# A change to a kernel

A Trainium2 kernel in raw Bass for eight cores. Each change is traced through the code before it is run; then its result is given, and at the end why.

## The inputs

From the reference program:

~~~python
D_MODEL = 1024
BATCH = 1
SEQ = 512
DEPTH = 1
N_ATTN_HEADS = 8
HEAD_DIM = 64
ATTN_WIDTH = N_ATTN_HEADS * HEAD_DIM
MOBA_BLOCK = 256
MOBA_TOPK = 3
MOBA_Q_BLOCK = 64
N_SGU_GROUPS = 8
SGU_GROUP_DIM = 64
SGU_WIDTH = N_SGU_GROUPS * SGU_GROUP_DIM
SGU_CHUNK = 128
D_FF = 2816
CONV_WIDTH = 3
N_MOD = 6
EPS = 1e-6
IN_WIDTH = 3 * ATTN_WIDTH + 2 * SGU_WIDTH + 2 * D_MODEL
kernel_name = 'hybrid_moba_gmlp_convffn_adaln'
_drawn_inputs = setup_inputs
def setup_inputs(seed: int = 0) -> dict:
    key = jax.random.key(seed)
    ks = jax.random.split(key, 18)
    def nrm(k, shape, scale):
        return jax.random.normal(k, shape, jnp.float32) * scale
    L = DEPTH
    return {
        'x': nrm(ks[0], (BATCH, SEQ, D_MODEL), 1.0),
        'c': nrm(ks[1], (BATCH, D_MODEL), 1.0),
        'w_mod': nrm(ks[2], (L, D_MODEL, N_MOD * D_MODEL), 0.5 * D_MODEL ** -0.5),
        'b_mod': nrm(ks[3], (L, N_MOD * D_MODEL), 0.02),
        'g_mix': 1.0 + nrm(ks[4], (L, D_MODEL), 0.05),
        'w_in': nrm(ks[5], (L, D_MODEL, IN_WIDTH), D_MODEL ** -0.5),
        'g_sgu': 1.0 + nrm(ks[6], (L, SGU_WIDTH), 0.05),
        'w_sgu_s': nrm(ks[7], (L, N_SGU_GROUPS, SGU_CHUNK, SGU_CHUNK), SGU_CHUNK ** -0.5),
        'b_sgu_s': 1.0 + nrm(ks[8], (L, N_SGU_GROUPS, SGU_CHUNK), 0.1),
        'w_attn_br': nrm(ks[9], (L, ATTN_WIDTH, D_MODEL), ATTN_WIDTH ** -0.5),
        'w_sgu_br': nrm(ks[10], (L, SGU_WIDTH, D_MODEL), SGU_WIDTH ** -0.5),
        'w_out': nrm(ks[11], (L, D_MODEL, D_MODEL), D_MODEL ** -0.5),
        'g_ffn': 1.0 + nrm(ks[12], (L, D_MODEL), 0.05),
        'w_up': nrm(ks[13], (L, D_MODEL, 2 * D_FF), D_MODEL ** -0.5),
        'w_conv': nrm(ks[14], (L, CONV_WIDTH, 2 * D_FF), CONV_WIDTH ** -0.5),
        'b_conv': nrm(ks[15], (L, 2 * D_FF), 0.02),
        'w_down': nrm(ks[16], (L, D_FF, D_MODEL), D_FF ** -0.5),
        'g_final': 1.0 + nrm(ks[17], (D_MODEL,), 0.05),
    }
def setup_inputs(seed=0):
    import zlib
    import numpy as np
    out = dict(_drawn_inputs(seed))
    spreads = {}
    factors = {'b_mod': 2.904,
     'g_mix': 6.102,
     'g_sgu': 8.0,
     'b_sgu_s': 5.113,
     'g_ffn': 4.069,
     'b_conv': 8.0}
    for name, (base, spread) in spreads.items():
        noise = np.random.default_rng([zlib.crc32(name.encode()), seed]).standard_normal(out[name].shape)
        drawn = base * np.exp(spread * noise) if base else spread * noise
        out[name] = jnp.asarray(drawn.astype(out[name].dtype))
    for name, factor in factors.items():
        out[name] = (out[name] * factor).astype(out[name].dtype)
    return out
~~~

## The kernel

This version passes the check below. Parts that the changes do not touch are left out, as marked.

~~~python
from contextlib import ExitStack
import concourse.bass as bass
from concourse import mybir
P = 128
CORES = 8
D_MODEL, SEQ, HEADS, HEAD_DIM = 1024, 512, 8, 64
WIDTH = HEADS * HEAD_DIM
GROUPS, CHUNK = 8, 128
D_FF = 2816
EPS = 1e-6
KC = D_MODEL // P
WC = WIDTH // P
FC = D_FF // P
TT = SEQ // P
OWN = SEQ // CORES
HALO = 2
ROWS = OWN + HALO
WINDOW = CHUNK + OWN
FIRST = WINDOW - ROWS
LATER = WINDOW - P
N = 512
MASKED = -3.0e38
TILE = 2 * N
BLOCKS = TILE // P
T_KV = 0
T_Q = T_KV + KC
T_VS = T_Q + WC
T_U = T_VS + KC // 2
T_GATES = T_U + WC
T_BRANCH = T_GATES + 2 * KC
T_OUT = T_BRANCH + 2 * KC // 2
T_UP = T_OUT + KC
UP_GROUPS = FC // 2
BEHIND = 2
UP_AT = [T_UP + 4 * g + 2 * max(0, g - BEHIND) for g in range(UP_GROUPS)]
DOWN_AT = [UP_AT[g + BEHIND] + 4 if g + BEHIND < UP_GROUPS else UP_AT[-1] + 6 + 2 * (g + BEHIND - UP_GROUPS)
           for g in range(UP_GROUPS)]
TILES = T_UP + 3 * FC
PAIR = 2
SLOTS = 16
UNDER_WAY = 5
SHIFT_M, SCALE_M, GATE_M, SHIFT_F, SCALE_F, GATE_F = (KC * n for n in range(6))
MODS = [at + k for k in range(KC) for at in (SCALE_M, SHIFT_M)]
MODS += [at + k for at in (GATE_M, SCALE_F, SHIFT_F, GATE_F) for k in range(KC)]
STREAM = []
late = iter(range(2 * KC, 6 * KC))
def more(*what, mods=0):
    STREAM.extend([*what, *(("mod", next(late)) for _ in range(mods))])
for k in range(KC):
    more(("mod", 2 * k), ("mod", 2 * k + 1), ("tile", T_KV + k), mods=2 * (k >= 2))
for t in range(T_Q, T_GATES):
    more(("tile", t), mods=(t - T_Q) % 3 == 2)
for t in range(T_GATES, T_BRANCH):
    more(("tile", t), mods=(t - T_GATES) % 2)
more(*(("tile", t) for t in range(T_BRANCH, T_UP)))
for g in range(UP_GROUPS):
    more(*(("tile", t) for t in range(UP_AT[g], UP_AT[g] + 4)), mods=2 * (g < 4))
    if g >= BEHIND:
        more(("tile", DOWN_AT[g - BEHIND]), ("tile", DOWN_AT[g - BEHIND] + 1))
more(*(("tile", t) for t in range(DOWN_AT[-BEHIND], TILES)))
assert len(STREAM) == TILES + len(MODS) and len(MODS) == 6 * KC and len(STREAM) % PAIR == 0
PLACE = {what: n for n, what in enumerate(STREAM)}
UP_BANKS = (0, 1, 6, 7)
OUT_BANKS = (2, 3, 7)
DOWN_BANK, OWN_BANK, GATE_BANK, GAIN_BANK = 2, 3, 4, 5
LAST = 2
LAST_BANKS = (GATE_BANK, GAIN_BANK, 0)
PARTS = [slice(0, N // 2), slice(N // 2, 3 * N // 4), slice(3 * N // 4, N)]
HALVES = [slice(n * N // 2, (n + 1) * N // 2) for n in range(2)]
C_BMOD = 0
C_GMIX = C_BMOD + 6 * KC
C_GFFN = C_GMIX + KC
C_WCONV = C_GFFN + KC
C_BCONV = C_WCONV + 3 * 2 * FC
C_GSGU = C_BCONV + 2 * FC
C_GFINAL = C_GSGU + WC
C_KEEP = C_GFINAL + KC
C_ROW = C_KEEP + 1
N_COLS = C_ROW + 1
F32 = mybir.dt.float32
ALU = mybir.AluOpType
ACT = mybir.ActivationFunctionType
def decoder_slice(nc, xT, cols_in, c_in, stream, w_near, w_far, few_in, out):
    with ExitStack() as ctx:
        def sem(name):
            return ctx.enter_context(nc.semaphore(name))
        def sb(name, shape):
            return ctx.enter_context(nc.sbuf_tensor(name, shape, F32))
        ring = sb("ring", [P, SLOTS, PAIR * TILE])
        h = sb("h", [P, KC, SEQ])
        kT = sb("kT", [P, WC, SEQ])
        v = sb("v", [P, TT, WIDTH])
        vs = sb("vs", [P, 2, WIDTH])
        vs_squares = sb("vs_squares", [P, 2, WIDTH])
        spatial = sb("spatial", [P, 2, GROUPS + 1, ROWS])
        few = sb("few", [2, WC * ROWS + SEQ])
        half_of = sb("half_of", [2, P])
        bias = sb("bias", [P, WC, ROWS])
        mask = sb("mask", [ROWS, SEQ])
        c_act = sb("c_act", [P, D_MODEL])
        cols = sb("cols", [P, N_COLS])
        mod_sum = sb("mod_sum", [P, 6 * KC])
        mod = sb("mod", [P, 6 * KC])
        gain = sb("gain", [P, 2, KC])
        ident = sb("ident", [P, P])
        ones = sb("ones", [P, P])
        eps = sb("eps", [P, 1])
        small = sb("small", [P, 24])
        rstd = sb("rstd", [P, SEQ])
        own = sb("own", [P, KC, ROWS])
        own_squares = sb("own_squares", [P, KC, ROWS])
        own_rstd = sb("own_rstd", [P, 1, ROWS])
        qT = sb("qT", [P, WC, ROWS])
        u = sb("u", [P, WC, ROWS])
        mixed = sb("mixed", [P, WC, ROWS])
        gates = sb("gates", [P, 2 * KC, ROWS])
        probs = sb("probs", [ROWS, 2, SEQ])
        probsT = sb("probsT", [P, 2, TT, ROWS])
        attn = sb("attn", [P, WC, ROWS])
        merged = sb("merged", [P, KC, ROWS])
        h2 = sb("h2", [P, KC, ROWS])
        conv = sb("conv", [P, 3, 4, OWN])
        glu = sb("glu", [P, FC, OWN])
        pair = sb("pair", [P, P])
        bank = [ctx.enter_context(nc.psum_tensor(f"bank{n}", [P, N], F32)) for n in range(8)]
        def square(k):
            return (kT, v)[k // WC][:, k % WC]
        def turned(b):
            return bank[b][:, :WC * ROWS].rearrange("p (c r) -> p c r", r=ROWS)
        def out_bank(c):
            return bank[OUT_BANKS[c % 3]][:, :ROWS]
        diagonal = kT.rearrange("p c (n q) -> p (c n) q", q=P)
        own_tok, gate_tok, gain_tok, final = (v[:, n] for n in range(4))
        scaled = kT[:, 0]
        cols_landed = sem("cols_landed")
        c_landed = sem("c_landed")
        x_landed = [sem(f"x_landed{n}") for n in range(4)]
        sgu_landed = sem("sgu_landed")
        few_landed = sem("few_landed")
        few_spread = sem("few_spread")
        mask_built = sem("mask_built")
        bias_saved = sem("bias_saved")
        half_built = sem("half_built")
        landed = [sem(f"landed{n}") for n in range(SLOTS)]
        last_landed = [sem(f"last_landed{n}") for n in range(1 + len(PARTS))]
        out_landed = sem("out_landed")
        consts_built = sem("consts_built")
        dve_order = sem("dve_order")
        tile_done = sem("tile_done")
        mod_used = sem("mod_used")
        c_spread = sem("c_spread")
        c_ready = sem("c_ready")
        own_saved = sem("own_saved")
        squared = sem("squared")
        summed_four = sem("summed_four")
        squares_summed = sem("squares_summed")
        root_ready = sem("root_ready")
        normed = sem("normed")
        mod_ready = sem("mod_ready")
        h_ready = sem("h_ready")
        kv_done = sem("kv_done")
        k_ready = sem("k_ready")
        v_ready = sem("v_ready")
        qT_ready = sem("qT_ready")
        vs_ready = sem("vs_ready")
        vs_mean_ready = sem("vs_mean_ready")
        vs_root_ready = sem("vs_root_ready")
        vs_normed = sem("vs_normed")
        spatial_masked = sem("spatial_masked")
        u_ready = sem("u_ready")
        spatial_done = sem("spatial_done")
        gated = sem("gated")
        scores_done = sem("scores_done")
# ... lines 174 to 189 left out
        conv_begun = sem("conv_begun")
        conv_done = sem("conv_done")
        silu_done = sem("silu_done")
        glu_ready = sem("glu_ready")
        down_in = sem("down_in")
        pair_built = sem("pair_built")
        diagonal_ready = sem("diagonal_ready")
        spread_done = sem("spread_done")
        spread_saved = sem("spread_saved")
        summed_but_last = sem("summed_but_last")
        last_done = sem("last_done")
        rstd_ready = sem("rstd_ready")
        out_ready = [sem(f"out_ready{n}") for n in range(2)]
        def wait_landed(engine, what):
            entry = PLACE[what] // PAIR
            engine.wait_ge(landed[entry % SLOTS], 16 * (entry // SLOTS + 1))
        def wait_tiles(engine, t):
            engine.wait_ge(tile_done, t)
        def lies_at(what):
            place = PLACE[what]
            return ring[:, place // PAIR % SLOTS, place % PAIR * TILE:(place % PAIR + 1) * TILE]
        def tile_at(t):
            return lies_at(("tile", t))
        block = ctx.enter_context(nc.Block())
        @block.sync
        def _(sp):
            def load_x(n):
                chunks = slice(n * KC // 4, (n + 1) * KC // 4)
                sp.dma_start(h[:, chunks], xT[n]).then_inc(x_landed[n], 16)
            def load(entry):
                if entry >= SLOTS:
                    for of, m in STREAM[(entry - SLOTS) * PAIR:(entry - SLOTS + 1) * PAIR]:
                        sp.wait_ge(mod_used if of == "mod" else tile_done, m + 1)
                if entry >= UNDER_WAY:
                    sp.wait_ge(landed[(entry - UNDER_WAY) % SLOTS], 16 * ((entry - UNDER_WAY) // SLOTS + 1))
                slot = entry % SLOTS
                if entry < len(STREAM) // PAIR - 1:
                    sp.dma_start(ring[:, slot], stream[:, entry]).then_inc(landed[slot], 16)
                else:
                    for n, part in enumerate((slice(0, TILE), *(slice(TILE + 2 * p.start, TILE + 2 * p.stop) for p in PARTS))):
                        sp.dma_start(ring[:, slot, part], stream[:, entry, part]).then_inc(last_landed[n], 16)
            sp.dma_start(c_act[:1], c_in).then_inc(c_landed, 16)
            for n in range(4):
                load_x(n)
            sp.dma_start(cols[:], cols_in).then_inc(cols_landed, 16)
            for entry in range(len(STREAM) // PAIR):
                if entry == PLACE["tile", T_Q] // PAIR:
                    sp.dma_start(spatial[:, 0], w_near).then_inc(sgu_landed, 16)
                    sp.dma_start(spatial[:LATER, 1], w_far).then_inc(sgu_landed, 16)
                    sp.dma_start(few[:], few_in).then_inc(few_landed, 16)
                load(entry)
            for n in range(2):
                sp.wait_ge(out_ready[n], 1)
                sp.dma_start(out[:, HALVES[n]], final[:, HALVES[n]]).then_inc(out_landed, 16)
            sp.wait_ge(out_landed, 32)
        @block.gpsimd
        def _(pool):
            pool.memset(eps[:], EPS).then_inc(consts_built, 1)
            pool.memset(ones[:], 1.0).then_inc(consts_built, 1)
            pool.wait_ge(consts_built, 2)
            pool.affine_select(out=ident[:], in_=ones[:], compare_op=ALU.is_equal, fill=0.0, base=0,
                               pattern=[[-1, P]], channel_multiplier=1).then_inc(consts_built, 1)
            for n in range(4):
                pool.wait_ge(x_landed[n], 16)
            pool.tensor_copy(own[:], h[:, :, FIRST:WINDOW]).then_inc(own_saved, 1)
            pool.wait_ge(consts_built, 3)
            for n, source in enumerate((ident, pair)):
                if n:
                    pool.wait_ge(pair_built, n)
                pool.affine_select(out=pair[:], in_=source[:], compare_op=ALU.not_equal, fill=1.0, base=OWN * (1 - 2 * n),
                                   pattern=[[-1, P]], channel_multiplier=1).then_inc(pair_built, 1)
            halves_at = dict(pattern=[[1, P]], fill=0.0, compare_op=ALU.is_ge)
            pool.affine_select(out=half_of[:], in_=ones[:2], base=0, channel_multiplier=-(P // 2), **halves_at).then_inc(half_built, 1)
            pool.wait_ge(half_built, 1)
            halves_at = dict(pattern=[[-1, P]], fill=0.0, compare_op=ALU.is_ge)
            pool.affine_select(out=half_of[:], in_=half_of[:], base=P // 2 - 1, channel_multiplier=P // 2, **halves_at) \
                .then_inc(half_built, 1)
            pool.wait_ge(cols_landed, 16)
            for of, (source, at) in enumerate(((cols, C_GFINAL), (mod, GATE_F))):
                pool.wait_ge(mod_ready, KC + 2 + of)
                for c in range(KC):
                    pool.tensor_scalar(diagonal[:, of * KC + c], ident[:], source[:, at + c:at + c + 1], None, ALU.mult) \
                        .then_inc(diagonal_ready, 1)
        @block.scalar
        def _(act):
            for k in range(0, KC, 2):
                act.wait_ge(x_landed[k // 2], 16)
                act.activation(square(k), h[:, k], ACT.Square).then_inc(squared, 1)
                if k >= WC:
                    n = (k - WC) // 2
                    act.wait_ge(c_spread, n + 1)
                    act.activation(c_act[:, n * N:(n + 1) * N], bank[1 + n][:], ACT.Silu).then_inc(c_ready, 1)
            act.wait_ge(squares_summed, 1)
            act.wait_ge(consts_built, 1)
            act.activation(rstd[:], bank[0][:], ACT.Sqrt, scale=1.0 / D_MODEL, bias=eps[:]).then_inc(root_ready, 1)
            for k in range(KC):
                act.wait_ge(normed, k + 1)
                act.wait_ge(mod_ready, k + 1)
                act.activation(h[:, k], h[:, k], ACT.Identity, scale=gain[:, 0, k:k + 1],
                               bias=mod[:, SHIFT_M + k:SHIFT_M + k + 1]).then_inc(h_ready, 1)
            for c in range(WC):
                act.wait_ge(kv_done, c + 1)
                act.copy(kT[:, c], bank[c][:]).then_inc(k_ready, 1)
            act.wait_ge(few_spread, 2)
            act.copy(bias[:], turned(1)).then_inc(bias_saved, 1)
            wait_tiles(act, T_VS)
            act.activation(qT[:], turned(2), ACT.Copy, scale=HEAD_DIM ** -0.5).then_inc(qT_ready, 1)
            wait_tiles(act, T_U)
            act.activation(vs[:, 0], bank[4][:], ACT.Gelu_apprx_tanh).then_inc(vs_ready, 1)
            act.activation(vs[:LATER, 1], bank[5][:LATER], ACT.Gelu_apprx_tanh).then_inc(vs_ready, 1)
            wait_tiles(act, T_GATES)
            act.activation(u[:], turned(6), ACT.Gelu_apprx_tanh).then_inc(u_ready, 1)
            act.wait_ge(vs_mean_ready, 1)
            act.activation(small[:, 4:6], small[:, 2:4], ACT.Sqrt).then_inc(vs_root_ready, 1)
            for i in range(1 + WC):
                if i:
                    for e in range(2):
                        act.wait_ge(probs_turned, 2 * (i - 1) + e + 1)
                        if i > 1:
                            act.wait_ge(heads_done, i - 1)
                        act.copy(probsT[:, e], turned(2 + e)).then_inc(probsT_ready, 1)
                    wait_tiles(act, T_GATES + WC * i)
                    act.activation(gates[:, (i - 1) * WC:i * WC], turned(4 + (i - 1) % 2), ACT.Tanh, scale=0.5) \
                        .then_inc(gate_ready, 1)
                if i < WC:
                    for e in range(2):
                        act.wait_ge(scores_masked, 2 * i + e + 1)
                        act.activation(probs[:, e], probs[:, e], ACT.Exp, scale=-1.0, bias=small[:ROWS, 8 + e:9 + e],
                                       accum_out=small[:ROWS, 10 + e:11 + e]).then_inc(exp_done, 1)
            act.wait_ge(heads_done, WC)
            act.copy(attn[:], turned(7)).then_inc(attn_ready, 1)
            def load_root():
                act.activation(small[:1, 19:20], eps[:1], ACT.Sqrt)
            load_root()
            for c in range(KC):
                act.wait_ge(mixed_in, c + 1)
                act.activation(own_squares[:, c], own[:, c], ACT.Square).then_inc(own_squared, 1)
            act.wait_ge(own_summed, 1)
            act.activation(own_rstd[:, 0], bank[5][:, :ROWS], ACT.Sqrt, scale=1.0 / D_MODEL, bias=eps[:]) \
                .then_inc(own_root_ready, 1)
            act.wait_ge(own_scaled, 2)
            act.wait_ge(mod_ready, KC + 2)
            for k in range(WC, KC):
                act.activation(h2[:, k], h2[:, k], ACT.Identity, scale=gain[:, 1, k:k + 1],
                               bias=mod[:, SHIFT_F + k:SHIFT_F + k + 1]).then_inc(h2_begun, 1)
            def begin_conv(g):
                wait_tiles(act, UP_AT[g] + 4)
                if g >= 3:
                    act.wait_ge(glu_ready, g - 2)
                for j in range(4):
                    at = 2 * g + j % 2 + j // 2 * FC
                    act.activation(conv[:, g % 3, j], turned(UP_BANKS[g % 4])[:, j, HALO:], ACT.Identity,
                                   scale=cols[:, C_WCONV + 2 * 2 * FC + at:C_WCONV + 2 * 2 * FC + at + 1],
                                   bias=cols[:, C_BCONV + at:C_BCONV + at + 1]).then_inc(conv_begun, 1)
            def silu(g):
                act.wait_ge(conv_done, g + 1)
                act.activation(conv[:, g % 3, :2], conv[:, g % 3, :2], ACT.Silu).then_inc(silu_done, 1)
            for g in range(UP_GROUPS + 1):
                if g < UP_GROUPS - 1:
# ... lines 349 to 353 left out
                for at, spread, to, b in ((5, KC, own_tok, OWN_BANK), (6, KC, gain_tok, GAIN_BANK), (9, 2 * KC, gate_tok, GATE_BANK)):
                    if g == at:
                        act.wait_ge(spread_done, spread)
                        act.copy(to, bank[b][:]).then_inc(spread_saved, 1)
            load_root()
            for n, part in enumerate(PARTS):
                act.wait_ge(down_in, n + 1)
                act.activation(vs_squares[:, 0, part], final[:, part], ACT.Square, accum_out=small[:, 12 + n:13 + n]) \
                    .then_inc(own_squared, 1)
            act.wait_ge(own_summed, 2)
            act.activation(small[:, 16:17], bank[OWN_BANK][:, :1], ACT.Sqrt, scale=1.0 / D_MODEL, bias=eps[:]) \
                .then_inc(own_root_ready, 1)
            act.wait_ge(rstd_ready, 1)
            act.activation(final[:, HALVES[1]], scaled[:, HALVES[1]], ACT.Copy, scale=small[:, 15:16]).then_inc(out_ready[1], 1)
        @block.vector
        def _(dve):
            order = [0]
            def then(ins):
                order[0] += 1
                ins.then_inc(dve_order, 1)
                dve.wait_ge(dve_order, order[0])
            summed = [0]
            def sum_mods(count):
                for i in range(summed[0], summed[0] + count):
                    wait_landed(dve, ("mod", i))
                    w = lies_at(("mod", i))
                    dve.tensor_tensor_reduce(w, w, c_act[:], 1.0, 0.0, ALU.mult, ALU.add, mod_sum[:, MODS[i]:MODS[i] + 1]) \
                        .then_inc(mod_used, 1)
                summed[0] += count
            def add_bias(at, width):
                dve.wait_ge(mod_used, summed[0])
                return dve.tensor_tensor(mod[:, at:at + width], mod_sum[:, at:at + width],
                                         cols[:, C_BMOD + at:C_BMOD + at + width], ALU.add)
            def find_gain(n, at, g_at, k, width):
                return dve.scalar_tensor_tensor(out=gain[:, n, k:k + width], in0=mod[:, at + k:at + k + width], scalar=1.0,
                                                in1=cols[:, g_at + k:g_at + k + width], op0=ALU.add, op1=ALU.mult)
            def early_mod(k):
                sum_mods(2)
                add_bias(SHIFT_M + k, 1)
                then(add_bias(SCALE_M + k, 1))
                find_gain(0, SCALE_M, C_GMIX, k, 1).then_inc(mod_ready, 1)
            for pair in range(KC // 2):
                k = 2 * pair
                dve.wait_ge(x_landed[pair], 16)
                then(dve.tensor_tensor(square(k + 1), h[:, k + 1], h[:, k + 1], ALU.mult))
                dve.wait_ge(squared, pair + 1)
                ins = dve.tensor_tensor(square(k), square(k), square(k + 1), ALU.add)
                if pair % 2:
                    then(ins)
                    dve.tensor_tensor(square(k - 2), square(k - 2), square(k), ALU.add).then_inc(summed_four, 1)
            dve.wait_ge(c_ready, 2)
            dve.wait_ge(cols_landed, 16)
            early_mod(0)
            dve.wait_ge(root_ready, 1)
            then(dve.reciprocal(rstd[:], rstd[:]))
            dve.wait_ge(own_saved, 1)
            for k in range(KC):
                dve.tensor_tensor(h[:, k], h[:, k], rstd[:], ALU.mult).then_inc(normed, 1)
                if k + 1 < KC:
                    early_mod(k + 1)
            sum_mods(12)
            for n in range(TT):
                if n < TT - 1:
                    dve.wait_ge(kv_done, WC + n + 1)
                else:
                    wait_tiles(dve, T_Q)
                dve.tensor_copy(v[:, n], bank[4 + n][:]).then_inc(v_ready, 1)
            sum_mods(4)
            dve.wait_ge(few_spread, 1)
            dve.tensor_scalar(mask[:], bank[0][:ROWS], cols[:ROWS, C_ROW:C_ROW + 1], MASKED, ALU.is_gt, ALU.mult) \
                .then_inc(mask_built, 1)
            dve.wait_ge(sgu_landed, 16 * 2)
            for n, rows in enumerate((P, LATER)):
                weights, counts = spatial[:rows, n, :GROUPS], spatial[:rows, n, GROUPS:]
                dve.tensor_tensor(weights, weights, counts.broadcast_to([rows, GROUPS, ROWS]), ALU.mult).then_inc(spatial_masked, 1)
            dve.wait_ge(mask_built, 1)
            def find_vs_mean():
                then(dve.memset(small[:, 0:2], 1.0))
                for n, rows in enumerate((P, LATER)):
                    dve.wait_ge(vs_ready, n + 1)
                    then(dve.tensor_tensor_reduce(vs_squares[:rows, n], vs[:rows, n], vs[:rows, n], 1.0, 0.0,
                                                  ALU.mult, ALU.add, small[:rows, n:n + 1]))
                dve.tensor_scalar(small[:, 2:4], small[:, 0:2], 1.0 / WIDTH, EPS, ALU.mult, ALU.add) \
                    .then_inc(vs_mean_ready, 1)
            def norm_vs():
                dve.wait_ge(vs_root_ready, 1)
                then(dve.reciprocal(small[:, 6:8], small[:, 4:6]))
                for n, rows in enumerate((P, LATER)):
                    dve.tensor_scalar(vs[:rows, n], vs[:rows, n], small[:rows, 6 + n:7 + n], None, ALU.mult) \
                        .then_inc(vs_normed, 1)
            def mask_scores(i):
                for e in range(2):
                    n = 2 * i + e
                    dve.wait_ge(scores_done, n + 1)
                    if i:
                        dve.wait_ge(probs_turned, n - 1)
                    dve.tensor_tensor_reduce(probs[:, e], bank[e][:ROWS], mask[:], -1.0, -MASKED, ALU.add, ALU.min,
                                             small[:ROWS, 8 + e:9 + e]).then_inc(scores_masked, 1)
            def norm_probs(i):
                for e in range(2):
                    dve.wait_ge(exp_done, 2 * i + e + 1)
                    then(dve.reciprocal(small[:ROWS, 20 + e:21 + e], small[:ROWS, 10 + e:11 + e]))
                    dve.tensor_scalar(probs[:, e], probs[:, e], small[:ROWS, 20 + e:21 + e], None, ALU.mult) \
                        .then_inc(probs_ready, 1)
            find_vs_mean()
            norm_vs()
            for i in range(WC):
                mask_scores(i)
                norm_probs(i)
                sum_mods(2)
                if i == 1:
                    dve.wait_ge(spatial_done, 1)
# ... lines 466 to 470 left out
                    then(ins)
                    dve.tensor_tensor(u[:], u[:], mixed[:], ALU.mult).then_inc(gated, 1)
            add_bias(SHIFT_F, KC).then_inc(mod_ready, 1)
            add_bias(GATE_M, KC)
# ... lines 475 to 483 left out
            for n in range(2):
                half = slice(n * WC, (n + 1) * WC)
                wait_tiles(dve, T_BRANCH + KC // 2 + 2 * (n + 1))
                then(dve.scalar_tensor_tensor(out=gates[:, half], in0=gates[:, half], scalar=1.0, in1=turned((4, 6)[n]),
                                              op0=ALU.add, op1=ALU.mult))
                dve.tensor_tensor(merged[:, half], merged[:, half], gates[:, half], ALU.add).then_inc(merged_ready, 1)
            for c in range(KC):
                wait_tiles(dve, T_OUT + c + 1)
                dve.scalar_tensor_tensor(out=own[:, c], in0=out_bank(c), scalar=mod[:, GATE_M + c:GATE_M + c + 1], in1=own[:, c],
                                         op0=ALU.mult, op1=ALU.add).then_inc(mixed_in, 1)
            dve.wait_ge(own_root_ready, 1)
            then(dve.reciprocal(own_rstd[:], own_rstd[:]))
# ... lines 496 to 510 left out
            def add_taps(g):
                for tap in (1, 0):
                    if tap:
                        dve.wait_ge(conv_begun, 4 * (g + 1))
                    for j in range(4):
                        at = C_WCONV + tap * 2 * FC + 2 * g + j % 2 + j // 2 * FC
                        ins = dve.scalar_tensor_tensor(out=conv[:, g % 3, j], in0=turned(UP_BANKS[g % 4])[:, j, tap:tap + OWN],
                                                       scalar=cols[:, at:at + 1], in1=conv[:, g % 3, j],
                                                       op0=ALU.mult, op1=ALU.add)
                        if tap and j == 3:
                            then(ins)
                ins.then_inc(conv_done, 1)
            def gate_glu(g):
                dve.wait_ge(silu_done, g + 1)
                dve.tensor_tensor(glu[:, 2 * g:2 * g + 2], conv[:, g % 3, :2], conv[:, g % 3, 2:], ALU.mult) \
                    .then_inc(glu_ready, 1)
            for g in range(UP_GROUPS + 1):
# ... lines 528 to 533 left out
                if g < 4:
                    sum_mods(2)
                    if g == 3:
                        add_bias(GATE_F, KC).then_inc(mod_ready, 1)
            wait_tiles(dve, DOWN_AT[-LAST])
            dve.wait_ge(spread_saved, 3)
            then(dve.tensor_tensor(final, bank[DOWN_BANK][:], gate_tok, ALU.mult))
            dve.tensor_tensor(own_tok, own_tok, final, ALU.add).then_inc(summed_but_last, 1)
            dve.wait_ge(summed_but_last, 1)
            for n, part in enumerate(PARTS):
                dve.wait_ge(last_done, n + 1)
                then(dve.tensor_tensor(final[:, part], bank[LAST_BANKS[n]][:, :part.stop - part.start], gate_tok[:, part], ALU.mult))
                dve.tensor_tensor(final[:, part], final[:, part], own_tok[:, part], ALU.add).then_inc(down_in, 1)
            for n, part in enumerate(PARTS):
                dve.wait_ge(down_in, n + 1)
                ins = dve.tensor_tensor(scaled[:, part], final[:, part], gain_tok[:, part], ALU.mult)
            then(ins)
            dve.wait_ge(own_root_ready, 2)
            dve.reciprocal(small[:, 15:16], small[:, 16:17]).then_inc(rstd_ready, 1)
            dve.wait_ge(rstd_ready, 1)
            dve.tensor_scalar(final[:, HALVES[0]], scaled[:, HALVES[0]], small[:, 15:16], None, ALU.mult).then_inc(out_ready[0], 1)
        @block.tensor
        def _(pe):
            def halves(to, w, moving, first, last):
                for e in range(2):
                    at = slice(P // 2 * e, P // 2 * (e + 1))
                    ins = pe.matmul(to[at], w[:, at], moving, start=first, stop=last)
                return ins
            def dense(to, t, first, blocks, moving):
                for b in range(blocks):
                    at = slice((first + b) * P, (first + b + 1) * P)
                    ins = halves(to, tile_at(t)[:, at], moving(b), b == 0, b == blocks - 1)
                return ins
            def own_h(k):
                return h[:, k, FIRST:WINDOW]
            def of(source):
                return lambda k: source[:, k]
            def turn(source, in_bank):
                for c in range(WC):
                    ins = pe.transpose(turned(in_bank)[:, c], source[:, c * P:(c + 1) * P], ident[:ROWS, :ROWS])
                return ins
            pe.wait_ge(consts_built, 2)
            pe.wait_ge(c_landed, 16)
            for n in range(2):
                pe.matmul(bank[1 + n][:], ones[:1], c_act[:1, n * N:(n + 1) * N], start=True, stop=True).then_inc(c_spread, 1)
            for n in range(2):
                pe.wait_ge(summed_four, n + 1)
                ins = pe.matmul(bank[0][:], ones[:], square(4 * n), start=n == 0, stop=n == 1)
            ins.then_inc(squares_summed, 1)
            pe.wait_ge(c_ready, 2)
            pe.wait_ge(root_ready, 1)
            for k in range(KC):
                t = T_KV + k
                pe.wait_ge(h_ready, k + 1)
                wait_landed(pe, ("tile", t))
                w = tile_at(t)
                for c in range(WC):
                    ins = pe.matmul(bank[c][:], w[:, c * P:(c + 1) * P], h[:, k], start=k == 0, stop=k == KC - 1)
                    if k == KC - 1:
                        ins.then_inc(kv_done, 1)
                for n in range(TT):
                    ins = pe.matmul(bank[4 + n][:], h[:, k, n * P:(n + 1) * P], w[:, N:], start=k == 0, stop=k == KC - 1)
                    if k == KC - 1 and n < TT - 1:
                        ins.then_inc(kv_done, 1)
                ins.then_inc(tile_done, 1)
            pe.wait_ge(few_landed, 16)
            pe.wait_ge(k_ready, 2)
            pe.wait_ge(half_built, 2)
            pe.matmul(bank[0][:ROWS], ones[:1, :ROWS], few[:1, WC * ROWS:], start=True, stop=True).then_inc(few_spread, 1)
            pe.matmul(bank[1][:, :WC * ROWS], half_of[:], few[:, :WC * ROWS], start=True, stop=True).then_inc(few_spread, 1)
            pe.wait_ge(k_ready, 3)
            for c in range(WC):
# ... lines 606 to 608 left out
            for j in range(KC // 2):
                wait_landed(pe, ("tile", T_VS + j))
                for half in range(2):
                    k, w = 2 * j + half, tile_at(T_VS + j)[:, half * N:(half + 1) * N]
                    pe.matmul(bank[4][:], h[:, k, :P], w, start=k == 0, stop=k == KC - 1)
                    ins = pe.matmul(bank[5][:LATER], h[:, k, P:WINDOW], w, start=k == 0, stop=k == KC - 1)
                ins.then_inc(tile_done, 1)
            def score(p):
                for e in range(2):
                    rows = slice(64 * e, 64 * e + 64)
                    if p:
                        pe.wait_ge(scores_masked, 2 * p - 1 + e)
                    pe.matmul(bank[e][:ROWS], qT[rows, p], kT[rows, p], start=True, stop=True).then_inc(scores_done, 1)
            def turn_probs(p):
                for e in range(2):
                    n = 2 * p + e
                    pe.wait_ge(probs_ready, n + 1)
                    if p:
                        pe.wait_ge(probsT_ready, n - 1)
                    turn(probs[:, e], 2 + e).then_inc(probs_turned, 1)
            def weigh_values(p):
                pe.wait_ge(probsT_ready, 2 * p + 2)
                for e in range(2):
                    head = slice((2 * p + e) * HEAD_DIM, (2 * p + e + 1) * HEAD_DIM)
                    for n in range(TT):
                        ins = pe.matmul(turned(7)[64 * e:64 * e + 64, p], v[:, n, head], probsT[:, e, n],
                                        start=n == 0, stop=n == TT - 1)
                ins.then_inc(heads_done, 1)
            def mix_tokens():
                pe.wait_ge(vs_normed, 2)
                pe.wait_ge(spatial_masked, 2)
                pe.wait_ge(u_ready, 1)
                for g in range(GROUPS):
                    at = slice(g * HEAD_DIM, (g + 1) * HEAD_DIM)
                    to = turned(6)[64 * (g % 2):64 * (g % 2) + 64, g // 2]
                    pe.matmul(to, vs[:, 0, at], spatial[:, 0, g], start=True, stop=False)
                    ins = pe.matmul(to, vs[:LATER, 1, at], spatial[:LATER, 1, g], start=False, stop=True)
                ins.then_inc(spatial_done, 1)
# ... lines 647 to 650 left out
            score(0)
            pe.wait_ge(v_ready, TT)
            for c in range(WC):
                wait_landed(pe, ("tile", T_U + c))
                dense(turned(6)[:, c], T_U + c, 0, BLOCKS, own_h).then_inc(tile_done, 1)
            pe.wait_ge(vs_ready, 2)
            pe.wait_ge(consts_built, 3)
            for i in range(WC):
                if i:
# ... lines 660 to 672 left out
            def branch(t, to, source):
                wait_landed(pe, ("tile", t))
                dense(to[:, t % 2 * 2], t, 0, WC, of(source))
                dense(to[:, t % 2 * 2 + 1], t, WC, WC, of(source)).then_inc(tile_done, 1)
# ... lines 677 to 688 left out
            def merged_part(k):
                pe.wait_ge(merged_ready, k // WC + 1)
                return merged[:, k]
            for c in range(KC):
                if c >= 3:
                    pe.wait_ge(mixed_in, c - 2)
                wait_landed(pe, ("tile", T_OUT + c))
                dense(out_bank(c), T_OUT + c, 0, BLOCKS, of(merged) if c else merged_part).then_inc(tile_done, 1)
            for c in range(KC):
                pe.wait_ge(own_squared, c + 1)
                ins = pe.matmul(bank[5][:, :ROWS], ones[:], own_squares[:, c], start=c == 0, stop=c == KC - 1)
            ins.then_inc(own_summed, 1)
            def h2_part(k):
                pe.wait_ge(h2_ready, k // WC + 1)
                return h2[:, k]
            def by_tokens(b, c):
                return bank[b][c // WC * OWN:(c // WC + 1) * OWN, c % WC * P:(c % WC + 1) * P]
            def spread_own_and_gain(c):
                pe.wait_ge(diagonal_ready, c + 1)
                pe.matmul(by_tokens(OWN_BANK, c), own[:, c, HALO:], ident[:], start=True, stop=True)
                pe.matmul(by_tokens(GAIN_BANK, c), ones[:, :OWN], diagonal[:, c], start=True, stop=True).then_inc(spread_done, 1)
            def spread_gate(c):
                pe.wait_ge(diagonal_ready, KC + c + 1)
                pe.matmul(by_tokens(GATE_BANK, c), ones[:, :OWN], diagonal[:, KC + c], start=True, stop=True).then_inc(spread_done, 1)
            def down(g):
                pe.wait_ge(glu_ready, g + 1)
                for n in range(2):
                    f, t = 2 * g + n, DOWN_AT[g] + n
                    wait_landed(pe, ("tile", t))
                    for e in range(2):
                        ins = pe.matmul(bank[DOWN_BANK][OWN * e:OWN * (e + 1)], glu[:, f], tile_at(t)[:, e * N:(e + 1) * N],
                                        start=f == 0, stop=f == FC - 2 * LAST - 1)
                    ins.then_inc(tile_done, 1)
            pe.wait_ge(mixed_in, KC)
            pe.wait_ge(own_root_ready, 1)
            for g in range(UP_GROUPS):
                if g >= 4:
                    pe.wait_ge(conv_done, g - 3)
                for j in range(4):
                    t = UP_AT[g] + j
                    wait_landed(pe, ("tile", t))
                    dense(turned(UP_BANKS[g % 4])[:, j], t, 0, BLOCKS, h2_part if t == T_UP else of(h2)).then_inc(tile_done, 1)
                if g >= BEHIND:
                    down(g - BEHIND)
# ... lines 733 to 764 left out
def kernel(**inputs):
# ... lines 766 to 768 left out
    def a(name):
        return np.asarray(inputs[name])
    def columns(rows):
        return rows.reshape(-1, P).T
    def by_rows(w):
        k, n = w.shape
        return w.reshape(k // (2 * P), 2, P, n // N, N).transpose(3, 0, 2, 1, 4).reshape(-1, P, TILE)
    def by_outputs(w):
        k, n = w.shape
        blocks = w.reshape(k // P, P, n // P, P).transpose(2, 0, 1, 3).reshape(-1, BLOCKS, P, P)
        return blocks.transpose(0, 2, 1, 3).reshape(-1, P, TILE)
# ... lines 780 to 795 left out
        "stream": np.stack([w_modT[MODS[n]] if kind == "mod" else tiles[n] for kind, n in STREAM])
# ... lines 797 to 801 left out
    for core in range(CORES):
# ... lines 803 to 820 left out
    aps = [nc.dram_tensor(name, maps[0][name].shape, mybir.dt.from_np(maps[0][name].dtype), kind="ExternalInput").ap()
           for name in names]
    out = nc.dram_tensor("out", (P, N), F32, kind="ExternalOutput").ap()
# ... lines 824 to 827 left out
~~~

## The check

Each version is built for the chip and then run in the instruction-level simulator with its race detector on. The run must end, and the outputs must be finite and agree with the reference within bounds. A version can fail by a data race, a semaphore race, a deadlock, NaN or inf, wrong values, a read of memory that it has not written, or a refusal by the build. The simulator fills memory that was never written with NaN and refuses most reads of bytes that still belong to an earlier tile.

## Change 1, to the kernel above

~~~diff
--- before.py
+++ after.py
@@ -62,6 +62,7 @@
 PLACE = {what: n for n, what in enumerate(STREAM)}
 UP_BANKS = (0, 1, 6, 7)
 OUT_BANKS = (2, 3, 7)
+SUM_BANKS, RSTD_BANK = (0, 3, 4, 5), 7
 DOWN_BANK, OWN_BANK, GATE_BANK, GAIN_BANK = 2, 3, 4, 5
 LAST = 2
 LAST_BANKS = (GATE_BANK, GAIN_BANK, 0)
@@ -125,6 +126,9 @@
         bank = [ctx.enter_context(nc.psum_tensor(f"bank{n}", [P, N], F32)) for n in range(8)]
         def square(k):
             return (kT, v)[k // WC][:, k % WC]
+        diagonals = vs_squares[:, 0]
+        def rstd_by_tokens(n):
+            return diagonals[:, n * P:(n + 1) * P]
         def turned(b):
             return bank[b][:, :WC * ROWS].rearrange("p (c r) -> p c r", r=ROWS)
         def out_bank(c):
@@ -142,6 +146,7 @@
         bias_saved = sem("bias_saved")
         half_built = sem("half_built")
         landed = [sem(f"landed{n}") for n in range(SLOTS)]
+        second_landed = sem("second_landed")
         last_landed = [sem(f"last_landed{n}") for n in range(1 + len(PARTS))]
         out_landed = sem("out_landed")
         consts_built = sem("consts_built")
@@ -152,9 +157,13 @@
         c_ready = sem("c_ready")
         own_saved = sem("own_saved")
         squared = sem("squared")
-        summed_four = sem("summed_four")
+        squared_too = sem("squared_too")
         squares_summed = sem("squares_summed")
         root_ready = sem("root_ready")
+        rstd_found = sem("rstd_found")
+        rstd_diagonal = [sem(f"rstd_diagonal{n}") for n in range(2)]
+        rstd_spread = sem("rstd_spread")
+        rstd_saved = sem("rstd_saved")
         normed = sem("normed")
         mod_ready = sem("mod_ready")
         h_ready = sem("h_ready")
@@ -202,6 +211,8 @@
         out_ready = [sem(f"out_ready{n}") for n in range(2)]
         def wait_landed(engine, what):
             entry = PLACE[what] // PAIR
+            if PLACE[what] == 1:
+                engine.wait_ge(second_landed, 16)
             engine.wait_ge(landed[entry % SLOTS], 16 * (entry // SLOTS + 1))
         def wait_tiles(engine, t):
             engine.wait_ge(tile_done, t)
@@ -223,7 +234,10 @@
                 if entry >= UNDER_WAY:
                     sp.wait_ge(landed[(entry - UNDER_WAY) % SLOTS], 16 * ((entry - UNDER_WAY) // SLOTS + 1))
                 slot = entry % SLOTS
-                if entry < len(STREAM) // PAIR - 1:
+                if not entry:
+                    sp.dma_start(ring[:, slot, :TILE], stream[:, entry, :TILE]).then_inc(landed[slot], 16)
+                    sp.dma_start(ring[:, slot, TILE:], stream[:, entry, TILE:]).then_inc(second_landed, 16)
+                elif entry < len(STREAM) // PAIR - 1:
                     sp.dma_start(ring[:, slot], stream[:, entry]).then_inc(landed[slot], 16)
                 else:
                     for n, part in enumerate((slice(0, TILE), *(slice(TILE + 2 * p.start, TILE + 2 * p.stop) for p in PARTS))):
@@ -272,16 +286,26 @@
                         .then_inc(diagonal_ready, 1)
         @block.scalar
         def _(act):
+            def load_root():
+                act.activation(small[:1, 19:20], eps[:1], ACT.Sqrt)
+            act.wait_ge(consts_built, 1)
             for k in range(0, KC, 2):
                 act.wait_ge(x_landed[k // 2], 16)
                 act.activation(square(k), h[:, k], ACT.Square).then_inc(squared, 1)
-                if k >= WC:
-                    n = (k - WC) // 2
-                    act.wait_ge(c_spread, n + 1)
-                    act.activation(c_act[:, n * N:(n + 1) * N], bank[1 + n][:], ACT.Silu).then_inc(c_ready, 1)
-            act.wait_ge(squares_summed, 1)
-            act.wait_ge(consts_built, 1)
-            act.activation(rstd[:], bank[0][:], ACT.Sqrt, scale=1.0 / D_MODEL, bias=eps[:]).then_inc(root_ready, 1)
+                if not k:
+                    for n in range(2):
+                        act.wait_ge(c_spread, n + 1)
+                        act.activation(c_act[:, n * N:(n + 1) * N], bank[1 + n][:], ACT.Silu).then_inc(c_ready, 1)
+                if k == 2:
+                    load_root()
+            for n in range(TT):
+                act.wait_ge(squares_summed, n + 1)
+                act.activation(small[:, n:n + 1], bank[SUM_BANKS[n]][:, :1], ACT.Sqrt, scale=1.0 / D_MODEL, bias=eps[:]).then_inc(root_ready, 1)
+            act.wait_ge(rstd_found, 1)
+            for n in (0, 1):
+                act.activation(rstd_by_tokens(n), ident[:], ACT.Copy, scale=small[:, TT + n:TT + n + 1]).then_inc(rstd_diagonal[0], 1)
+            act.wait_ge(rstd_spread, 2)
+            act.copy(rstd[:], bank[RSTD_BANK][:]).then_inc(rstd_saved, 1)
             for k in range(KC):
                 act.wait_ge(normed, k + 1)
                 act.wait_ge(mod_ready, k + 1)
@@ -318,8 +342,6 @@
                                        accum_out=small[:ROWS, 10 + e:11 + e]).then_inc(exp_done, 1)
             act.wait_ge(heads_done, WC)
             act.copy(attn[:], turned(7)).then_inc(attn_ready, 1)
-            def load_root():
-                act.activation(small[:1, 19:20], eps[:1], ACT.Sqrt)
             load_root()
             for c in range(KC):
                 act.wait_ge(mixed_in, c + 1)
@@ -388,29 +410,30 @@
                 return dve.scalar_tensor_tensor(out=gain[:, n, k:k + width], in0=mod[:, at + k:at + k + width], scalar=1.0,
                                                 in1=cols[:, g_at + k:g_at + k + width], op0=ALU.add, op1=ALU.mult)
             def early_mod(k):
-                sum_mods(2)
+                sum_mods(2 * (k + 1) - summed[0])
                 add_bias(SHIFT_M + k, 1)
                 then(add_bias(SCALE_M + k, 1))
                 find_gain(0, SCALE_M, C_GMIX, k, 1).then_inc(mod_ready, 1)
             for pair in range(KC // 2):
                 k = 2 * pair
                 dve.wait_ge(x_landed[pair], 16)
-                then(dve.tensor_tensor(square(k + 1), h[:, k + 1], h[:, k + 1], ALU.mult))
-                dve.wait_ge(squared, pair + 1)
-                ins = dve.tensor_tensor(square(k), square(k), square(k + 1), ALU.add)
-                if pair % 2:
-                    then(ins)
-                    dve.tensor_tensor(square(k - 2), square(k - 2), square(k), ALU.add).then_inc(summed_four, 1)
+                dve.tensor_tensor(square(k + 1), h[:, k + 1], h[:, k + 1], ALU.mult).then_inc(squared_too, 1)
+            dve.wait_ge(consts_built, 3)
+            dve.wait_ge(root_ready, TT)
+            dve.reciprocal(small[:, TT:2 * TT], small[:, :TT]).then_inc(rstd_found, 1)
+            dve.wait_ge(rstd_found, 1)
+            for n in (2, 3):
+                dve.tensor_scalar(rstd_by_tokens(n), ident[:], small[:, TT + n:TT + n + 1], None, ALU.mult).then_inc(rstd_diagonal[1], 1)
             dve.wait_ge(c_ready, 2)
             dve.wait_ge(cols_landed, 16)
+            sum_mods(1)
+            dve.wait_ge(own_saved, 1)
+            dve.wait_ge(rstd_saved, 1)
+            dve.tensor_tensor(h[:, 0], h[:, 0], rstd[:], ALU.mult).then_inc(normed, 1)
             early_mod(0)
-            dve.wait_ge(root_ready, 1)
-            then(dve.reciprocal(rstd[:], rstd[:]))
-            dve.wait_ge(own_saved, 1)
-            for k in range(KC):
+            for k in range(1, KC):
                 dve.tensor_tensor(h[:, k], h[:, k], rstd[:], ALU.mult).then_inc(normed, 1)
-                if k + 1 < KC:
-                    early_mod(k + 1)
+                early_mod(k)
             sum_mods(12)
             for n in range(TT):
                 if n < TT - 1:
@@ -576,12 +599,17 @@
             pe.wait_ge(c_landed, 16)
             for n in range(2):
                 pe.matmul(bank[1 + n][:], ones[:1], c_act[:1, n * N:(n + 1) * N], start=True, stop=True).then_inc(c_spread, 1)
+            for k in range(KC):
+                pe.wait_ge(squared_too if k % 2 else squared, k // 2 + 1)
+                for n in range(TT):
+                    ins = halves(bank[SUM_BANKS[n]][:, :1], square(k)[:, n * P:(n + 1) * P], ones[:, :1], k == 0, k == KC - 1)
+                    if k == KC - 1:
+                        ins.then_inc(squares_summed, 1)
             for n in range(2):
-                pe.wait_ge(summed_four, n + 1)
-                ins = pe.matmul(bank[0][:], ones[:], square(4 * n), start=n == 0, stop=n == 1)
-            ins.then_inc(squares_summed, 1)
+                pe.wait_ge(rstd_diagonal[n], 2)
+                pe.matmul(bank[RSTD_BANK][:, n * N // 2:(n + 1) * N // 2], ones[:], diagonals[:, n * N // 2:(n + 1) * N // 2],
+                          start=True, stop=True).then_inc(rstd_spread, 1)
             pe.wait_ge(c_ready, 2)
-            pe.wait_ge(root_ready, 1)
             for k in range(KC):
                 t = T_KV + k
                 pe.wait_ge(h_ready, k + 1)
~~~

### Trace

1. The hunks in order.
- Constants: `SUM_BANKS = (0, 3, 4, 5)`, `RSTD_BANK = 7`.
- Names: `diagonals = vs_squares[:, 0]` and `rstd_by_tokens(n)`, its 128-column blocks.
- Semaphores: `second_landed`, `squared_too`, `rstd_found`, two `rstd_diagonal`, `rstd_spread` and `rstd_saved` added; `summed_four` dropped.
- `wait_landed`: one more wait for place 1. SP: entry 0 is split into two DMAs.
- Scalar: `load_root` moved up and called once more; both Silus after the k=0 square; four roots into `small[:, 0:4]`; two diagonals; copy of bank 7 to `rstd`. The later `def load_root` goes.
- Vector: odd squares without adding; reciprocal into `small[:, 4:8]`; two diagonals; mods reordered.
- Tensor: square sums per token, two spreading matmuls, wait on `root_ready` removed.

2. Entry 0. STREAM begins mod 0, mod 1, tile 0, so entry 0 holds mods 0 and 1. The first DMA writes `ring[:, 0, :1024]` and gives `landed[0]` 16. The second writes columns 1024 to 2047 and gives `second_landed` 16. Mod 0 has place 0 and waits `landed[0] >= 16`; mod 1 has place 1 and waits `second_landed >= 16` as well. Could entry 16 overwrite slot 0 while the second half is still in flight? Its load waits `mod_used >= 1` and `>= 2`, and the second increment comes from an instruction behind the `second_landed` wait. Entry 16 then takes `landed[0]` to 32, as `16 * (16 // 16 + 1)` expects. Entry 5 waits `landed[0] >= 16`, which only the first half feeds, so the two DMAs never share a semaphore.

3. Scalar start. `act.wait_ge(consts_built, 1)` used to stand behind `squares_summed`, whose producer had waited for 2. Can value 1 now be met by the wrong memset? Both come from the GpSimd queue, eps first and ones second. The Trainium skill's PSUM page states that this queue is strict FIFO. Its GPSIMD page warns that a core may run ahead into the next instruction, but an instruction completes only when all eight cores are done, and each core does eps before ones. Value 1 therefore means eps is written. `load_root` reads `eps[:1]` and writes `small[:1, 19:20]`, a column that no printed line reads.

4. Squares. Scalar writes k = 0, 2, 4, 6 with `squared` 1 to 4; Vector writes k = 1, 3, 5, 7 with `squared_too` 1 to 4. Tensor waits `k // 2 + 1` on the matching one: k=0 `squared` 1, k=3 `squared_too` 2, k=7 `squared_too` 4. Each square has its own chunk of `kT` or `v`; nothing is added in place any more, and the `then` calls dropped from the squares had only that to protect. Later writes of `kT` and `v` follow `kv_done`, after these reads on the tensor queue.

5. Sums. `halves(bank[b][:, :1], square(k)[:, n*P:(n+1)*P], ones[:, :1], ...)` takes 64 stationary columns and one moving column, output [64, 1] at partition 0 or 64. Output row m is the sum over the channels in the chunk of token n*128+m. Do the two starts clear each other? A start clears the quadrants it writes: 0-63 for one, 64-127 for the other, and each n has its own bank. Accumulation over k=0..7 stays intact. At k=7 the increment sits on the second half, and MATMULs complete in order, so `squares_summed` n+1 covers bank `SUM_BANKS[n]`. Scalar then reads bank 0 while Tensor may write bank 3: different banks. Banks 1 and 2, which hold the broadcast c, are untouched by this.

6. c path. Scalar after the k=0 square waits `c_spread` 1 and 2, whose matmuls come before any wait on `squared`. No cycle. Writing `c_act[:, :512]` after `c_spread` 1 may overlap the second matmul, which reads `c_act[:1, 512:]`; the bytes are disjoint. Banks 1 and 2 are next written in the KV loop behind `c_ready >= 2`.

7. Roots and reciprocal. Scalar writes `small[:, 0]` to `small[:, 3]` with `root_ready` reaching 4. Vector waits `root_ready` TT=4, writes `small[:, 4:8]`, and waits `rstd_found` 1 before its own reads of columns 6 and 7. That wait is needed, since the skill says the drain does not make a same-engine read-after-write safe, and it is there. Scalar reads columns 4 and 5 after `rstd_found`.
Who orders Scalar's read of `ident`? Scalar itself waited only for `consts_built` 1. Vector waits `consts_built` 3 before the reciprocal that raises `rstd_found`, so the ident write precedes it.

8. Later users of the same columns. `find_vs_mean` writes 0:2 and 2:4 on Vector; Scalar's writes of them preceded `root_ready` 4. Scalar rewrites 4:6 after `vs_mean_ready`, its own reads being ordered by its wait for `rstd_spread` 2, which Tensor raises after `rstd_diagonal[0]`, and Vector's write precedes that semaphore. Vector rewrites 6:8 after its own reads.

9. Spreading. Scalar fills columns 0-255 of `diagonals` (`rstd_diagonal[0]` = 2), Vector 256-511 (`rstd_diagonal[1]` = 2). Each 128x128 block is written whole before Tensor reads it, so no unwritten NaN enters. `ones.T @ diagonals` puts the rstd of token j in column j of every partition: the layout `rstd[:]` had. The second start in bank 7 clears the bits but leaves the first half's data, and nothing accumulates afterwards. Scalar copies the bank only at `rstd_spread >= 2`. Vector writes `vs_squares` again much later, after `rstd_saved`, which follows the matmul reads.

10. The removed `pe.wait_ge(root_ready, 1)`. Does anything now stop KV matmuls from overwriting banks 0, 3, 4, 5 or 7 under a Scalar read? The first KV matmul waits `h_ready >= 1`, raised by a Scalar activation that stands after all the roots and the copy and itself waits `normed`, which depends on `rstd_saved`. The order holds for every bank.

11. Vector norm loop. `sum_mods(1)` sets summed to 1; then normed 1; `early_mod(0)` sums 2-1=1 mod; `early_mod(1)` sums 4-2=2; `early_mod(7)` ends at 16. `sum_mods(12)` then starts at 16, as formerly. Before `h[:, 0]` is written, Scalar's square read is ordered by `rstd_saved`, Pool's copy by `own_saved`, and Vector's own squares, which read only the odd chunks, by `rstd_saved` too, through `squared_too`, Tensor and Scalar's copy. Tensor never read raw h. Trip k raises `normed` k+1 and `mod_ready` k+1, both of which Scalar awaits; Vector awaits nothing from Scalar inside the loop.

12. Ring progress. Vector takes mod 0 only after the diagonals. SP can fill all 16 slots before needing `mod_used`; entry 16 waits for it, but c, cols and x were issued before the stream, so no wait closes a circle.

13. Operands. Scalar Copy with a [P,1] SBUF scale, Vector `tensor_scalar` with a [P,1] fp32 scalar and fp32 PSUM reads are all legal; all new Vector inputs start at partition 0. Lines left out may read `rstd`, but its contents and layout are as before.

14. Weighing. No fault was found. The riskiest new access is Tensor's KV write of banks 0, 3, 4, 5 and 7 after its direct wait was removed; `pe.wait_ge(h_ready, k + 1)` closes it. Next is Scalar's read of `ident`, closed by Vector's `dve.wait_ge(consts_built, 3)` ahead of `rstd_found`. Forecast: the version should pass.

Verdict before the run: it passes the check (chance of passing: 89 in 100).

### Result

The version passed the check. It also gave the right result on a Trainium2 chip.

## Why change 1 passed

A near version failed with a data race:

~~~text
PsumBankConflict: PSUM bank conflict (core 0): Activation READ(bank7) and the earlier DVE READ(bank7) both use PSUM bank 7, partitions 0-31, and nothing orders them: the earlier instruction is DVE instruction #10 and engine Activation is only synchronized with DVE instructions through #7.
Prior Instruction I-675 : DVE TensorTensor wait:S[rstd_spread]>=2 out=[dt.float32@h_set:[[4096, 128], [1, 512]]] in=[dt.float32@h_set:[[4096, 128], [1, 512]], dt.float32@bank7_set:[[512, 128], [1, 512]]] op=AluOpType.mult  update:S[normed]++1
[cut]
~~~

From that version to this one:

~~~diff
--- before.py
+++ after.py
@@ -429,11 +429,10 @@
             sum_mods(1)
             dve.wait_ge(own_saved, 1)
-            dve.wait_ge(rstd_spread, 2)
-            dve.tensor_tensor(h[:, 0], h[:, 0], bank[RSTD_BANK][:], ALU.mult).then_inc(normed, 1)
+            dve.wait_ge(rstd_saved, 1)
+            dve.tensor_tensor(h[:, 0], h[:, 0], rstd[:], ALU.mult).then_inc(normed, 1)
             early_mod(0)
-            dve.wait_ge(rstd_saved, 1)
             for k in range(1, KC):
+                dve.tensor_tensor(h[:, k], h[:, k], rstd[:], ALU.mult).then_inc(normed, 1)
                 early_mod(k)
-                dve.tensor_tensor(h[:, k], h[:, k], rstd[:], ALU.mult).then_inc(normed, 1)
             sum_mods(12)
             for n in range(TT):
~~~

The weakest place is bank 7, which holds the spread reciprocal roots. Three engines have to do with it: Tensor writes it, and both Scalar and Vector want its value.

In this version only Scalar reads the roots from the bank, by `act.copy(rstd[:], bank[RSTD_BANK][:])` behind `act.wait_ge(rstd_spread, 2)`. Vector waits `dve.wait_ge(rstd_saved, 1)` and then multiplies `h[:, 0]` by the SBUF copy `rstd[:]`. The wait orders the write of `rstd` before its read, and taking the operand from SBUF keeps Vector out of the bank here; Vector next reads bank 7 for `v[:, 3]`, after the KV loop.

The near version had Vector wait `rstd_spread` 2 and read `bank[RSTD_BANK][:]` directly. Scalar's copy waited for the same value, so both reads were released together. The message names exactly this pair: Activation READ(bank7) against DVE READ(bank7), DVE instruction #10, with Activation synchronized only through #7. Its I-675 is the multiply with input bank7 that updates `normed`.

The rule is that two engines' accesses to one bank and quadrant need an order, reads included. The message applies it, and the Trainium skill's PSUM page states it for the chip too. Tensor's next write of bank 7, in the KV loop, is held by `pe.wait_ge(h_ready, k + 1)`, since that Scalar activation stands behind the copy.

The trace in hindsight. The forecast was right, and steps 9 to 11 carry it: the bank is copied at `rstd_spread >= 2`, the KV matmuls wait for `h_ready`, and Vector starts only after `rstd_saved`. The trace has a gap, though. It looked at Tensor writing under a Scalar read, but never asked which engines read bank 7, which is where the near version broke; step 11 uses `rstd_saved` only for the reads of `h`. The pass settles the removed `root_ready` wait, the split entry 0 and the one-column sums. Step 13 notes that left-out lines may read `rstd`; the result shows no harm there.

To carry over. When a change makes a value in PSUM available to two engines through one semaphore count, list every engine that reads that bank: two reads need an order as well, and a copy to SBUF with its own semaphore gives it.
